# A change to a kernel

A Trainium2 kernel in Tile. Each change is traced through the code before it is run; then its result is given, and at the end why.

## The inputs

From the reference program:

~~~python
D_MODEL = 1024
BATCH = 1
SEQ = 256
DEPTH = 2
N_A_LAYERS = (DEPTH + 1) // 2
N_C_LAYERS = DEPTH // 2
D_FF = 4 * D_MODEL
EPS = 1e-6
NEG = -1e30
CONV_WIDTH = D_MODEL // 2
CONV_GROUPS = 8
CONV_K = 3
MLA_HEADS = 8
MLA_NOPE = 64
MLA_ROPE = 32
MLA_V = 64
MLA_KV_RANK = 256
MLA_Q_RANK = 3 * MLA_KV_RANK
ROPE_THETA = 10000.0
MLA_Q_BLOCK = 128
A_IN = 3 * CONV_WIDTH + MLA_Q_RANK + MLA_KV_RANK + MLA_ROPE
A_MIX = CONV_WIDTH + MLA_HEADS * MLA_V
NSA_HEADS = 16
NSA_GROUPS = 4
NSA_REP = NSA_HEADS // NSA_GROUPS
NSA_DH = 64
CMP_LEN = 32
CMP_STRIDE = 16
SLC_LEN = 64
N_SEL = 16
WINDOW = 512
NSA_Q_BLOCK = 32
FORCE_BONUS = 1e4
KV_W = NSA_GROUPS * NSA_DH
C_MIX = NSA_HEADS * NSA_DH
C_IN = C_MIX + 6 * KV_W + 3 * NSA_HEADS
kernel_name = "hybrid_shortconv_mla_nsa_trunk"
_drawn_inputs = setup_inputs
def setup_inputs(seed: int = 0) -> dict:
    key = jax.random.key(seed)
    ks = jax.random.split(key, 24)
    nA, nC, D = N_A_LAYERS, N_C_LAYERS, D_MODEL
    gain = lambda k, shape: 1.0 + _normal(k, shape, 0.05)
    return {
        "x": _normal(ks[0], (BATCH, SEQ, D), 1.0),
        "norm_mix_pre": gain(ks[1], (DEPTH, D)),
        "norm_mix_post": gain(ks[2], (DEPTH, D)),
        "norm_mlp_pre": gain(ks[3], (DEPTH, D)),
        "norm_mlp_post": gain(ks[4], (DEPTH, D)),
        "mlp_w1": _normal(ks[5], (DEPTH, D, D_FF), D ** -0.5),
        "mlp_w2": _normal(ks[6], (DEPTH, D_FF, D), D_FF ** -0.5),
        "a_w_in": _normal(ks[7], (nA, D, A_IN), D ** -0.5),
        "a_conv_w": _normal(ks[8], (nA, CONV_K, CONV_WIDTH), CONV_K ** -0.5),
        "a_q_norm": gain(ks[9], (nA, MLA_Q_RANK)),
        "a_w_q_up": _normal(ks[10], (nA, MLA_Q_RANK, MLA_HEADS * (MLA_NOPE + MLA_ROPE)), MLA_Q_RANK ** -0.5),
        "a_kv_norm": gain(ks[11], (nA, MLA_KV_RANK)),
        "a_w_kv_up": _normal(ks[12], (nA, MLA_KV_RANK, MLA_HEADS * (MLA_NOPE + MLA_V)), MLA_KV_RANK ** -0.5),
        "a_w_out": _normal(ks[13], (nA, A_MIX, D), A_MIX ** -0.5),
        "c_w_in": _normal(ks[14], (nC, D, C_IN), D ** -0.5),
        "c_cmp_pe_k": _normal(ks[15], (nC, CMP_LEN, NSA_DH), 0.1),
        "c_cmp_w1_k": _normal(ks[16], (nC, CMP_LEN, NSA_DH, NSA_DH), (CMP_LEN * NSA_DH) ** -0.5),
        "c_cmp_w2_k": _normal(ks[17], (nC, NSA_DH, NSA_DH), NSA_DH ** -0.5),
        "c_cmp_pe_v": _normal(ks[18], (nC, CMP_LEN, NSA_DH), 0.1),
        "c_cmp_w1_v": _normal(ks[19], (nC, CMP_LEN, NSA_DH, NSA_DH), (CMP_LEN * NSA_DH) ** -0.5),
        "c_cmp_w2_v": _normal(ks[20], (nC, NSA_DH, NSA_DH), NSA_DH ** -0.5),
        "c_w_out": _normal(ks[21], (nC, C_MIX, D), C_MIX ** -0.5),
    }
def setup_inputs(seed=0):
    import zlib
    import numpy as np
    out = dict(_drawn_inputs(seed))
    spreads = {}
    factors = {'a_q_norm': 7.798, 'a_kv_norm': 4.996, 'c_cmp_pe_k': 8.0}
    for name, (base, spread) in spreads.items():
        noise = np.random.default_rng([zlib.crc32(name.encode()), seed]).standard_normal(out[name].shape)
        drawn = base * np.exp(spread * noise) if base else spread * noise
        out[name] = __import__('jax').numpy.asarray(drawn.astype(out[name].dtype))
    for name, factor in factors.items():
        out[name] = (out[name] * factor).astype(out[name].dtype)
    return out
~~~

## The kernel

This version passes the check below. Parts that the changes do not touch are left out, as marked.

~~~python
import heapq
from contextlib import ExitStack
import numpy as np
import concourse.bass as bass
import concourse.tile as tile
from concourse import mybir
from concourse._compat import with_exitstack
F32 = mybir.dt.float32
F32R = mybir.dt.float32r
AF = mybir.ActivationFunctionType
OP = mybir.AluOpType
AX = mybir.AxisListType
PSUM = bass.MemoryType.PSUM
P = 128
S = 256
D = 1024
EPS = 1e-6
NEG = -1e30
BIG = 3e38
A_HEADS = 8
C_HEADS = 16
GRP = 4
# ... lines 23 to 27 left out
class Trunk:
    def __init__(self, ctx, tc, A, out):
        self.tc, self.nc, self.A, self.out = tc, tc.nc, A, out
        self.cp = ctx.enter_context(tc.tile_pool(name="consts", bufs=1))
        self.mp = ctx.enter_context(tc.tile_pool(name="main", bufs=1))
        self.wp = ctx.enter_context(tc.tile_pool(name="weights", bufs=1))
        self.pa = ctx.enter_context(tc.tile_pool(name="acc", bufs=2, space=PSUM))
        self.pt = ctx.enter_context(tc.tile_pool(name="trp", bufs=2, space=PSUM))
        self.pool_no = 0
        self.clk, self.pend, self.seq, self.busy = 0.0, [], 0, False
# ... lines 38 to 48 left out
    def defer(self, ns, fn):
        heapq.heappush(self.pend, (self.clk + ns, self.seq, fn))
        self.seq += 1
    def rxof(self, rx, t):
        self.need(lambda: rx[t] is not None)
        return rx[t]
# ... lines 55 to 60 left out
    def mm(self, ps, a, b, start, stop, passes=1):
        self.nc.tensor.matmul(ps, a, b, start=start, stop=stop)
        n = 1
        for d in b.shape[1:]:
            n *= d
        self.tick(passes * max(25.0, n / 2.4 + 2.5))
    def tr(self, dst, src):
        self.nc.tensor.transpose(dst, src, self.ident)
        self.tick(109.0)
    def tr_r(self, dst, src):
        self.nc.tensor.transpose(dst.bitcast(F32R), src, self.ident_r)
        self.tick(56.0)
    def mm3(self, ps, x, w, start, stop):
        (xh, xl), (wh, wl) = x, w
        self.mm(ps, xh, wh, start, False)
        self.mm(ps, xh, wl, False, False)
        self.mm(ps, xl, wh, False, stop)
# ... lines 78 to 80 left out
    def small(self, w, tag, bufs=4):
        return self.mp.tile([P, w], F32, name=tag, tag=tag, bufs=bufs)
    def scratch(self, tag):
        return self.mp.tile([P, 512], F32, name=tag, tag=tag, bufs={"sq": 1, "pst": 2}[tag])
    def trp(self):
        return self.pt.tile([P, 4, P], F32, name="tr", tag="tr", bufs=2)
    def rstd_of(self, ms, eps, name):
        nc = self.nc
        r = self.mp.tile([P, 1], F32, name=name, tag="rstd", bufs=8)
        e = self.small(1, "mse")
        if isinstance(ms, tuple):
            nc.vector.tensor_scalar(e, ms[0], ms[1], eps, OP.add, OP.add)
        else:
            nc.vector.tensor_scalar(e, ms, eps, None, OP.add)
        nc.gpsimd.tensor_tensor(r, e, self.mhalf, op=OP.pow)
        return r
    def open_extra(self):
        self.xs = ExitStack()
        self.xp = self.xs.enter_context(self.pool("extra", side="right"))
    def close_extra(self):
        self.xs.close()
    def chunk(self, ap, k, n, pool_hi=False, extra=False):
        nc = self.nc
        raw = self.wp.tile([P, 1024], F32, name="raw", tag="raw", bufs=4)[:, :k * n]
        nc.sync.dma_start(raw, ap)
        pool, tag, bufs = (self.xp, "x", XB) if extra else (self.wp, "w", WB)
        hi = pool.tile([P, 1024], F32R, name=tag + "hi", tag=tag + "hi", bufs=bufs)[:, :k * n]
        lo = pool.tile([P, 1024], F32R, name=tag + "lo", tag=tag + "lo", bufs=bufs)[:, :k * n]
        m = k * n // 2
        for i in range(2):
            sl = slice(i * m, (i + 1) * m)
            if pool_hi:
                nc.gpsimd.tensor_scalar(hi[:, sl], raw[:, sl], 1.0, 1.0, OP.mult, OP.mult)
            else:
                nc.scalar.activation(hi[:, sl], raw[:, sl], AF.Copy)
            nc.vector.tensor_tensor(lo[:, sl], raw[:, sl], hi[:, sl].bitcast(F32), op=OP.subtract)
        return hi.rearrange("p (k n) -> p k n", k=k), lo.rearrange("p (k n) -> p k n", k=k)
    def acc(self, i):
        return self.pa.tile([P, 512], F32, name=f"acc{i % 2}", tag=f"acc{i % 2}", bufs=2)
    def xslice(self, x, t, kt):
        self.need(lambda: x[t][kt // 4] is not None)
        h, l = x[t][kt // 4]
        return h[:, kt % 4, :], l[:, kt % 4, :]
    def kstep(self, ps, x, t, kt, w, i, first, last):
        self.mm3(ps, self.xslice(x, t, kt), (w[0][:, i, :], w[1][:, i, :]), first, last)
    def chunks(self, wname, j, cs, k, n, pool_hi=False, extra=0):
        return [self.chunk(self.A[wname][j, c], k, n, pool_hi, i < extra) for i, c in enumerate(cs)]
    def group(self, x, wname, j, nkt, n, epi, side, k=2, order=(0, 1), cs=None, major="t"):
        for _ in self.group_steps(x, wname, j, nkt, n, epi, side, k, order, cs, major):
            pass
    def group_steps(self, x, wname, j, nkt, n, epi, side, k=2, order=(0, 1), cs=None, major="t"):
        if cs is None:
            cs = self.chunks(wname, j, range(nkt // k), k, n)
        ps = {}
        if major == "t":
            seq = [(t, kt) for t in order for kt in range(nkt)]
        else:
            seq = [(t, c * k + i) for c in range(nkt // k) for t in order for i in range(k)]
        for t, kt in seq:
            if t not in ps:
                ps[t] = self.acc(side)[:, :n]
            self.kstep(ps[t], x, t, kt, cs[kt // k], kt % k, kt == 0, kt == nkt - 1)
            if kt == nkt - 1:
                epi(t, ps[t])
            yield
    def xt_tile(self, part):
        return self.mp.tile([P, 4, P], F32R, name="xt" + part, tag="xt" + part, bufs=4)
    def split_scaled(self, parts):
        with self.tc.high_priority():
            self.split_scaled_(parts)
    def split_scaled_(self, parts):
        nc = self.nc
        for hi, lo, src, gcol in parts:
# ... lines 154 to 168 stand in the diff
        for i in range(2):
            self.nc.scalar.activation(self.scratch("sq"), self.X[t][:, i * 512:(i + 1) * 512], AF.Square,
                                      scale=1.0 / 32.0, accum_out=ms[:, i:i + 1])
        return self.rstd_of((ms[:, 0:1], ms[:, 1:2]), EPS, "rx")
    def square_sum(self, ms, i, src):
        with self.tc.high_priority():
            self.nc.scalar.activation(self.scratch("sq"), src, AF.Square, scale=1.0 / 32.0, accum_out=ms[:, i:i + 1])
    def finish(self, *a):
        with self.tc.high_priority():
            self.finish_(*a)
    def finish_(self, t, accs, ms, gp, idx, x, rx):
        nc = self.nc
        r = self.rstd_of((ms[:, 0:1], ms[:, 1:2]), EPS, "rp")
        for i in range(2):
            sl = slice(i * 512, (i + 1) * 512)
            tmp = self.scratch("pst")
            nc.vector.scalar_tensor_tensor(tmp, accs[i], r, gp[:, sl], OP.mult, OP.mult)
            nc.vector.tensor_tensor(self.X[t][:, sl], self.X[t][:, sl], tmp, op=OP.add)
            if idx == 4:
# ... lines 188 to 194 stand in the diff
            self.defer(5500.0, norm)
    def gain_post(self, i):
        g = self.mp.tile([P, D], F32, name="gpost", tag="gpost", bufs=1)
        self.nc.sync.dma_start(g, self.A["gpost"][i:i + 1, :].to_broadcast([P, D]))
        return g
    def two_sided(self, x, wname, nkt, fin, k=2, tail=4, head=None, ahead=None):
        W = self.A[wname]
        ps = [[None, None], [None, None]]
        begun = set()
        if head is not None:
# ... lines 205 to 208 left out
        def steps(c, cg, t, w):
            if ps[cg][t] is None:
                ps[cg][t] = self.acc(cg)
            for i in range(k):
                kt = c * k + i
                self.kstep(ps[cg][t], x, t, kt, w, i, (cg, t) not in begun, kt == nkt - 1)
                begun.add((cg, t))
        body = (nkt - tail) // k
        for c in range(body):
            for cg in range(2):
                if cg == 0 and c < done:
                    continue
                w = self.chunk(W[cg, c], k, 512)
                for t in range(2):
                    steps(c, cg, t, w)
        cs = [(c, cg, self.chunk(W[cg, c], k, 512)) for cg in range(2) for c in range(body, nkt // k)]
        if ahead is not None:
            ahead()
        for t in range(2):
            ms = self.small(2, "ms")
            for c, cg, w in cs:
# ... lines 230 to 233 left out
    def w1_ahead(self, layer):
        self.open_extra()
        self.ahead = self.chunks(f"w1_{layer}", 0, range(4), 2, 512, extra=XB)
    def mlp(self, layer, x, rx, fin):
        nc, A = self.nc, self.A
        with self.pool("hid") as hp:
            gp = self.gain_post(2 * layer + 1)
            hid = [[None] * 8 for _ in range(2)]
            def epi_for(j):
                def epi(t, ps):
                    r = hp.tile([P, 512], F32, name="hr", tag="hr", bufs=2)
                    nc.scalar.activation(r, ps, AF.Relu, scale=self.rxof(rx, t))
                    s = hp.tile([P, 512], F32, name="hs", tag="hs", bufs=3)
                    nc.vector.tensor_tensor(s, r, r, op=OP.mult)
                    def later():
                        pt = self.trp()
                        for i in range(4):
                            self.tr(pt[:, i, :], s[:, i * P:(i + 1) * P])
                        h = hp.tile([P, 4, P], F32R, name=f"hh{t}_{j}")
                        l = hp.tile([P, 4, P], F32R, name=f"hl{t}_{j}")
                        nc.scalar.activation(h, pt, AF.Copy)
                        nc.vector.tensor_tensor(l, pt, h.bitcast(F32), op=OP.subtract)
                        hid[t][j] = (h, l)
                    self.defer(3500.0, later)
                return epi
            self.group(x, f"w1_{layer}", 0, 8, 512, epi_for(0), 0, cs=self.ahead)
            self.close_extra()
            for j in range(1, 8):
                self.group(x, f"w1_{layer}", j, 8, 512, epi_for(j), j)
            def ahead():
                self.open_extra()
                self.ahead = self.chunks("c_in", 0, range(4), 2, 512, extra=XB)
            self.two_sided(hid, f"w2_{layer}", 32, lambda t, accs, ms: fin(t, accs, ms, gp),
                           ahead=ahead if layer == 0 else None)
    def mixer_a(self, x, rx, fin):
        nc, A = self.nc, self.A
        with ExitStack() as st:
            lp = st.enter_context(self.pool("la"))
            pp = st.enter_context(self.pool("laps", space=PSUM))
            qs = [lp.tile([P, A_HEADS, 96], F32, name=f"qs{t}") for t in range(2)]
            ks = [lp.tile([P, A_HEADS, 96], F32, name=f"ks{t}") for t in range(2)]
            vs = [lp.tile([P, A_HEADS, 64], F32, name=f"vs{t}") for t in range(2)]
            krr = [lp.tile([P, 32], F32, name=f"krr{t}") for t in range(2)]
            kin = [lp.tile([P, 32], F32, name=f"kin{t}") for t in range(2)]
            gcs = [lp.tile([P, 512], F32, name=f"gcs{t}") for t in range(2)]
            gbs = [lp.tile([P, 512], F32, name=f"gbs{t}") for t in range(2)]
            rope_t = lp.tile([P, 2, 2, 16], F32, name="rope")
            mask = lp.tile([P, 256], F32, name="mask")
            uT = lp.tile([P, 4, 2 + S], F32, name="uT")
            cT = [[None, None], [None, None]]
# ... lines 284 to 323 stand in the diff
                def heads_t(src, dst, j, t, name):
                    def fn():
                        pt = self.trp()
                        for i in range(4):
                            self.tr(pt[:96, i, :], src[t][:, 4 * j + i, :])
                        d = dst[:, 4 * j:4 * j + 4, t * P:(t + 1) * P]
                        if t == 0:
                            nc.scalar.activation(d, pt[:96], AF.Copy)
                        else:
                            nc.vector.tensor_copy(d, pt[:96])
                        ready[name, j, t] = True
                    return fn
                def epi_q(j):
                    def epi(t, ps):
                        q4 = qs[t][:, 4 * j:4 * j + 4, :]
                        p4 = ps.rearrange("p (h d) -> p h d", h=4)
                        qr = lp.tile([P, 128], F32, name="qr", tag="qr", bufs=2).rearrange("p (h d) -> p h d", h=4)
                        nc.scalar.activation(qr, p4[:, :, 64:96], AF.Copy, scale=rq[t])
                        nc.scalar.activation(q4[:, :, 0:64], p4[:, :, 0:64], AF.Copy, scale=rq[t])
                        self.rope(q4[:, :, 64:96], qr, rope_t[:, t], 4)
                        self.defer(3500.0, heads_t(qs, qT, j, t, "q"))
                    return epi
                def epi_k(t, ps):
                    nc.scalar.activation(ks[t][:, :, 0:64], ps.rearrange("p (h d) -> p h d", h=8), AF.Copy,
                                         scale=rkv[t])
                    for j in range(2):
# ... lines 350 to 367 stand in the diff
            mla = [[ap.tile([P, 4, P], F32R, name=f"ml{c}{t}") for c in "hl"] for t in range(2)]
            yps = [None]
            def head_qk(h):
                pr = []
                for t in range(2):
                    self.need(lambda: ("q", h // 4, t) in ready and ("k", h // 4, t) in ready)
                    nk = (t + 1) * P
                    sp = pp.tile([P, 512], F32, name="sc", tag="sc", bufs=1)[:, :nk]
                    self.mm(sp, qT[:, h, t * P:(t + 1) * P], kT[:, h, :nk], True, True, 4)
                    nm = self.small(1, "nm")
                    pb = ap.tile([P, 256], F32, name="pb", tag="pb", bufs=4)[:, :nk]
                    nc.vector.tensor_tensor_reduce(pb, sp, mask[:, 256 - nk:], -1.0, BIG, OP.add, OP.min, nm)
                    sm = self.small(1, "sm")
                    nc.scalar.activation(pb, pb, AF.Exp, bias=nm, scale=-1.0, accum_out=sm)
                    rs = self.small(1, "rs")
                    nc.vector.reciprocal(rs, sm)
                    nc.gpsimd.tensor_scalar(pb, pb, rs, 1.0, OP.mult, OP.mult)
                    pr.append(pb)
                self.defer(3400.0, lambda: head_t(h, pr))
            def head_t(h, pr):
                ptp = self.trp()
                self.tr(ptp[:, 0, :], pr[0])
                self.tr(ptp[:, 1, :], pr[1][:, 0:128])
                self.tr(ptp[:, 2, :], pr[1][:, 128:256])
                psb = ap.tile([P, 384], F32, name="psb", tag="psb", bufs=2)
                nc.vector.tensor_copy(psb.rearrange("p (a b) -> p a b", a=3), ptp[:, 0:3, :])
                self.defer(1200.0, lambda: head_pv(h, psb))
            def head_pv(h, psb):
                if h % 2 == 0:
                    yps[0] = pp.tile([P, 512], F32, name="yp", tag="yp", bufs=1)[:, :256]
                y = yps[0]
                o = y[64 * (h % 2):64 * (h % 2) + 64, :]
                self.mm(o, vs[0][:, h, :], psb[:, 0:256], True, False, 4)
                self.mm(o[:, 128:256], vs[1][:, h, :], psb[:, 256:384], False, True, 4)
                if h % 2 == 1:
                    for t in range(2):
                        mh, ml = mla[t]
                        nc.scalar.activation(mh[:, h // 2, :], y[:, t * P:(t + 1) * P], AF.Copy)
                        nc.vector.tensor_tensor(ml[:, h // 2, :], y[:, t * P:(t + 1) * P],
                                                mh[:, h // 2, :].bitcast(F32), op=OP.subtract)
                if h == A_HEADS - 1:
# ... lines 409 to 416 stand in the diff
                def later():
                    pt = self.trp()
                    for i in range(4):
                        self.tr(pt[:, i, :], u[:, i * P:(i + 1) * P])
                    nc.scalar.activation(uT[:, :, 2 + t * P:2 + (t + 1) * P], pt, AF.Copy)
                self.defer(1500.0, later)
            self.group(x, "a_in", 2, 8, 512, epi_hv, 0)
            def epi_gb(t, ps):
                nc.scalar.activation(gbs[t], ps, AF.Copy, scale=self.rxof(rx, t))
                cv = ap.tile([P, 4, P], F32, name="cv", tag="cv", bufs=2)
                for i in range(4):
                    w = self.cols[:, 40 + 3 * i:43 + 3 * i]
# ... lines 429 to 431 left out
                    nc.vector.scalar_tensor_tensor(a, u[1], w[:, 1:2], a, OP.mult, OP.add)
                    nc.vector.scalar_tensor_tensor(a, u[2], w[:, 2:3], a, OP.mult, OP.add)
                def later():
# ... lines 435 to 437 left out
                    for i in range(4):
                        self.tr(pt[:, i, :], gbs[t][:, i * P:(i + 1) * P])
                    nc.vector.tensor_tensor(cv, pt, cv, op=OP.mult)
                    nc.scalar.activation(mh, cv, AF.Copy)
                    nc.vector.tensor_tensor(ml, cv, mh.bitcast(F32), op=OP.subtract)
                    mixT[t][1] = (mh, ml)
                self.defer(1500.0, later)
            self.group(x, "a_in", 3, 8, 512, epi_gb, 1)
            gp = self.gain_post(0)
            self.two_sided(mixT, "a_out", 8, lambda t, accs, ms: fin(t, accs, ms, gp), ahead=lambda: self.w1_ahead(0))
    def rope(self, dst, src, tab, h):
# ... lines 449 to 452 left out
        x1, x2 = src[:, :, 0:16], src[:, :, 16:32]
# ... lines 454 to 458 left out
        nc.vector.tensor_tensor(dst[:, :, 16:32], dst[:, :, 16:32], a[:, :, 16:32], op=OP.add)
    def compress_blocks(self, pool, pp, z, tok, t):
        nc = self.nc
        pt = self.trp()
        for g in range(GRP):
            self.tr(pt[:, g, :], tok[:, g, :])
        nc.scalar.activation(z[0:64, 0:4, t * P:(t + 1) * P], pt[0:64], AF.Copy)
        lo = max(t * P - 1, 0)
        nc.vector.tensor_copy(z[64:128, 0:4, lo:(t + 1) * P - 1], pt[64:128, :, 1 - t:])
    def compress(self, pool, pp, z, w1, name, hout):
        nc = self.nc
        ph = pp.tile([P, 512], F32, name="sc", tag="sc", bufs=2)
        for i in range(16):
            self.mm(ph[0:64, 0:75], w1[:, i, :], z[:, :, 2 * i:2 * i + 225:16], i == 0, i == 15, 4)
# ... lines 473 to 475 left out
        nc.vector.tensor_scalar(xx, ph[0:64, 0:60], b, None, OP.add)
        y = pool.tile([64, 60], F32, name=name + "y")
        nc.vector.tensor_tensor(y, xx, xx, op=OP.mult)
        nc.vector.tensor_scalar(y, y, 0.044715, 1.0, OP.mult, OP.add)
        nc.vector.tensor_tensor(y, y, xx, op=OP.mult)
        nc.scalar.activation(y, y, AF.Exp, scale=-2.0 * 0.7978845608028654)
        nc.vector.tensor_scalar(y, y, 1.0, None, OP.add)
        nc.vector.reciprocal(y, y)
        hout(xx.rearrange("p (g n) -> p g n", g=GRP), y.rearrange("p (g n) -> p g n", g=GRP))
    def mixer_c(self, x, rx, fin):
        nc, A = self.nc, self.A
        with ExitStack() as st:
            lp = st.enter_context(self.pool("ca"))
            pp = st.enter_context(self.pool("caps", space=PSUM))
            cbias = lp.tile([P, 2, C_HEADS, 16], F32, name="cbias")
            has = lp.tile([P, 2], F32, name="has")
# ... lines 492 to 501 left out
            qT = [[lp.tile([P, 4, P], F32R, name=f"qT{t}{j}") for j in range(4)] for t in range(2)]
# ... lines 503 to 505 left out
            def rq_of(t):
                if rq[t] is None:
                    rq[t] = self.mp.tile([P, 1], F32, name=f"rq8{t}")
                    nc.vector.tensor_scalar(rq[t], self.rxof(rx, t), 0.125, None, OP.mult)
                return rq[t]
            with self.pool("cmp") as kp:
# ... lines 512 to 517 left out
                hv = kp.tile([64, GRP, 3, 16], F32, name="hv")
                nc.gpsimd.memset(hv, 0.0)
                left = [0]
                def epi_c(t, ps):
                    src = ps.rearrange("p (b d) -> p b d", b=8)[:, :, None, :].to_broadcast([P, 8, 2, 64])
                    nc.scalar.activation(tok[t].rearrange("p b (c d) -> p b c d", c=2), src, AF.Copy, scale=self.rxof(rx, t))
                    for i in range(2):
                        def fn(i=i):
                            self.compress_blocks(kp, pp, z[i], tok[t][:, 4 * i:4 * i + 4, :], t)
                            if t == 1:
                                self.defer(1500.0, lambda: fold(i))
                        self.defer(2200.0 + 700.0 * i, fn)
# ... lines 530 to 542 left out
                    ph = pp.tile([P, 512], F32, name="sc", tag="sc", bufs=2)
# ... lines 544 to 549 left out
                def last_v():
                    ph = pp.tile([P, 512], F32, name="sc", tag="sc", bufs=2)
# ... lines 552 to 554 left out
                    for par in range(2):
                        dst = vcs.rearrange("p (a b) d -> p a b d", b=2)[:, :, par, 64 * par:64 * par + 64]
                        src = ph[0:48, 0:256].rearrange("p (a b d) -> p a b d", a=2, b=2)[:, :, par, :]
# ... lines 558 to 560 left out
                def epi_k(t, ps):
# ... lines 562 to 577 left out
                    for i, (src, dst) in enumerate(((h, kTh), (l, kTl))):
                        for br in range(2):
                            self.defer(2200.0 + 1200.0 * i + 600.0 * br,
                                       lambda src=src, dst=dst, br=br: later(src, dst, br))
                def epi_v(br):
# ... lines 583 to 601 left out
                cs = self.ahead
# ... lines 603 to 617 left out
            def epi_q(j):
                def epi(t, ps):
                    q8 = qp.tile([P, 8, P], F32R, name="q8", tag="q8", bufs=1)
                    p8 = ps.rearrange("p (h d) -> p h d", h=8)
                    r = rq_of(t)
                    nc.scalar.activation(q8[:, :, 0:64], p8, AF.Copy, scale=r)
                    nc.vector.scalar_tensor_tensor(q8[:, :, 64:128], p8, r, q8[:, :, 0:64].bitcast(F32),
                                                   OP.mult, OP.subtract)
                    def later(i):
                        pt = self.trp()
                        for r in range(4):
                            self.tr_r(pt[:, r, :], q8[:, 4 * i + r, :])
                        nc.scalar.activation(qT[t][2 * j + i], pt, AF.Copy)
                        got.add((2 * j + i, t))
                    for i in range(2):
                        self.defer(1800.0 + 600.0 * i, lambda i=i: later(i))
                return epi
# ... lines 635 to 638 left out
            def out_steps():
                cs = self.chunks("c_out", 0, range(2), 2, 512, True)
# ... lines 641 to 661 left out
            def head_qk(gp, g, t, r):
                self.need(lambda: (g, t) in got)
                if (g, "b") not in biases:
                    b = biases[g, "b"] = qp.tile([P, REP, 256], F32, name="bias", tag="bias", bufs=2)
                    nc.sync.dma_start(b, A["bias"][:, g])
                bias = biases[g, "b"]
                h, nk = 4 * g + r, (t + 1) * P
                nb = t + 1
                sp = pp.tile([P, 512], F32, name="sc", tag="sc", bufs=2)[:, :2 * nk]
                for i, k in enumerate((kTh, kTl)):
                    self.mm(sp, qT[t][g][:, r, :], k[:, g, :, 0:nb, :].rearrange("p a b c -> p a (b c)"),
                            i == 0, i == 1)
                pb = qp.tile([P, 2 * nk], F32, name=f"pbn{t}", tag=f"pbn{t}", bufs=4)
                nm, sm, cf = self.small(2, "nm2"), self.small(2, "sm2"), self.small(2, "cf2")
                for br in range(2):
                    sl = slice(br * nk, (br + 1) * nk)
                    nc.vector.tensor_tensor_reduce(pb[:, sl], sp[:, sl], bias[:, r, 256 - nk:], -1.0, BIG,
                                                   OP.add, OP.min, nm[:, br:br + 1])
                    nc.scalar.activation(pb[:, sl], pb[:, sl], AF.Exp, bias=nm[:, br:br + 1], scale=-1.0,
                                         accum_out=sm[:, br:br + 1])
                nc.vector.reciprocal(sm, sm)
                nc.vector.tensor_tensor(cf, gates[t][:, 1:3, h], sm, op=OP.mult)
                for br in range(2):
                    sl = slice(br * nk, (br + 1) * nk)
                    nc.gpsimd.tensor_scalar(pb[:, sl], pb[:, sl], cf[:, br:br + 1], 1.0, OP.mult, OP.mult)
                return pb
            def head_t(gp, g, t, r, pb):
# ... lines 689 to 694 left out
                for b in range(n):
                    self.tr(pt[:, b, :], pb[:, b * P:(b + 1) * P])
                nc.scalar.activation(ph[:, :, r, :], pt[:, 0:n, :], AF.Copy)
                nc.vector.tensor_tensor(pl[:, :, r, :], pt[:, 0:n, :], ph[:, :, r, :].bitcast(F32), op=OP.subtract)
            def unit_pv(gp, g, t):
# ... lines 700 to 702 left out
                for b in range(2 * nb):
                    br, kb = b // nb, b % nb
                    vs = slice(par * P, (par + 1) * P)
# ... lines 706 to 708 left out
                mms.append((vcs[:, g, :], ("ptc", g, t)))
                for i, (a, b) in enumerate(mms):
                    pvq.append((gp, g, t, a, b, par == 0 and i == 0, par == 1 and i == len(mms) - 1))
            def pv(n):
                for _ in range(min(n, len(pvq))):
# ... lines 714 to 718 left out
                    self.mm(yps[gp, t], a, b, first, last)
                    if last:
# ... lines 721 to 723 left out
                        nc.scalar.activation(m2, y, AF.Copy)
# ... lines 725 to 730 left out
            for i, hd in enumerate(seq):
                if hd is not None:
                    gp, g, t, r = hd
                    if g % 2 == 0 and t == 1 and r == 0:
                        if gp == 1:
                            while fills[0] is not None:
                                fill(0, 650.0)
                            credit[0] = 0.0
                        for tt in (1, 0):
                            self.need(lambda: (2 * gp, tt) in got and (2 * gp + 1, tt) in got)
                            fns += self.cmp_scores(qp, pp, qT[tt], kc, cbias[:, tt], gates[tt], gp, tt, ptc)
                    prob[i] = head_qk(*hd)
                pv(4 if hd is not None else 8)
# ... lines 744 to 752 left out
                if 0 <= j < len(heads):
                    head_t(*heads[j], prob.pop(j))
                    if heads[j][3] == REP - 1:
                        late.append(heads[j][:3])
# ... lines 757 to 759 left out
            while fills[1] is not None:
# ... lines 761 to 764 left out
    def cmp_scores(self, qp, pp, qT, kc, cbias, gates, gp, t, ptc):
        nc = self.nc
        sp = pp.tile([P, 512], F32, name="sc", tag="sc", bufs=2)
        for h in range(8):
            g, r = 2 * gp + h // 4, h % 4
            self.mm(sp[:, h * 32:(h + 1) * 32], qT[g][:, r, :], kc[:, g].rearrange("p c n -> p (c n)"), True, True, 4)
        s3 = qp.tile([P, 8, 16], F32, name="cs3", tag="cs3", bufs=2)
        nc.vector.tensor_reduce(s3, sp[:, 0:256].rearrange("p (h c n) -> p h n c", h=8, c=2), AX.X, OP.add)
        nc.vector.tensor_tensor(s3, s3, cbias[:, 8 * gp:8 * gp + 8, :], op=OP.add)
        m = self.small(8, "cmx")
        nc.vector.tensor_reduce(m, s3, AX.X, OP.max)
        nc.vector.tensor_tensor(s3, s3, m[:, :, None].to_broadcast([P, 8, 16]), op=OP.subtract)
        nc.scalar.activation(s3, s3, AF.Exp)
        z = self.small(8, "csm")
        nc.vector.tensor_reduce(z, s3, AX.X, OP.add)
# ... lines 780 to 783 left out
        nc.scalar.activation(pc[:, :, 0:3:2, :], s3[:, :, None, :].to_broadcast([P, 8, 2, 16]), AF.Copy)
        nc.vector.tensor_tensor(pc[:, :, 1, :], s3, pc[:, :, 0, :].bitcast(F32), op=OP.subtract)
        def later(i):
# ... lines 787 to 790 left out
            nc.scalar.activation(o.rearrange("p (a b) -> p a b", a=4), pt[0:48], AF.Copy)
            ptc[2 * gp + i, t] = o
        return [lambda i=i: later(i) for i in range(2)]
    def start(self, x):
        nc, A = self.nc, self.A
        W = A["a_in"]
        cs = []
        with self.pool("init") as ip:
            raws = [ip.tile([P, 8, P], F32, name=f"x0{t}") for t in range(2)]
            def part(t, q):
                nc.sync.dma_start(raws[t][:, 4 * q:4 * q + 4, :], A["xT"][t, :, 4 * q:4 * q + 4, :])
                h, l = self.xt_tile("h"), self.xt_tile("l")
                self.split_scaled_([(h[:, i, :], l[:, i, :], raws[t][:, 4 * q + i, :],
# ... lines 804 to 815 stand in the diff
            self.rx0[t] = self.xnorm(t)
        nc.sync.dma_start(self.ident, A["ident"])
        nc.scalar.activation(self.ident_r, self.ident, AF.Copy)
        return cs
    def run(self):
        nc, A = self.nc, self.A
        self.ident = self.cp.tile([P, P], F32, name="ident")
        self.ident_r = self.cp.tile([P, P], F32R, name="ident_r")
# ... lines 824 to 829 stand in the diff
        self.rx0 = rx
        with self.tc.manual_schedule(engines={mybir.EngineType.PE}):
            for layer in range(2):
                for part in range(2):
                    idx = 2 * layer + part + 1
                    nx, nrx = [[None, None], [None, None]], [None, None]
                    def fin(t, accs, ms, gp, idx=idx, nx=nx, nrx=nrx):
                        self.finish(t, accs, ms, gp, idx, nx, nrx)
                    if part == 1:
                        self.mlp(layer, x, rx, fin)
                    elif layer == 0:
                        self.mixer_a(x, rx, fin)
                    else:
                        self.mixer_c(x, rx, fin)
                    x, rx = nx, nrx
@with_exitstack
def trunk(ctx: ExitStack, tc: tile.TileContext, A, out):
    Trunk(ctx, tc, A, out).run()
def _rows(w, k, n):
    K, N = w.shape
    r = w.reshape(K // (P * k), k, P, N // n, n).transpose(3, 0, 2, 1, 4)
    return np.ascontiguousarray(r.reshape(N // n, K // (P * k), P, k * n))
def _columns(v):
    return v.reshape(-1, P).T
def _pack(i):
    f = np.float32
# ... lines 856 to 860 left out
    a["cols"] = np.concatenate(
        [_columns(i["norm_mix_pre"][0]), _columns(i["norm_mlp_pre"][0]), _columns(i["norm_mix_pre"][1]),
         _columns(i["norm_mlp_pre"][1]), _columns(i["a_q_norm"][0]), _columns(i["a_kv_norm"][0]), cw], axis=1)
    a["gpost"] = np.stack([i["norm_mix_post"][0], i["norm_mlp_post"][0], i["norm_mix_post"][1],
                           i["norm_mlp_post"][1]])
    a["ident"] = np.eye(P, dtype=f)
    for l in range(2):
        a[f"w1_{l}"] = _rows(i["mlp_w1"][l], 2, 512)
        a[f"w2_{l}"] = _rows(i["mlp_w2"][l], 2, 512)
# ... lines 870 to 876 stand in the diff
    kv = i["a_w_kv_up"][0].reshape(256, 8, 2, 64).transpose(0, 2, 1, 3).reshape(256, 1024)
    a["a_kv"] = _rows(kv, 2, 512)
    wo = i["a_w_out"][0]
    a["a_out"] = _rows(np.concatenate([wo[512:], wo[:512]], axis=0), 2, 512)
    w = i["c_w_in"][0]
    q, kvs, gts = w[:, 0:1024], w[:, 1024:2560].reshape(D, 6, 256), w[:, 2560:2608]
    order = [kvs[:, j] for j in (0, 1, 2, 4)]
    a["c_in"] = _rows(np.concatenate(order + [q], axis=1), 2, 512)
    a["c_v0"] = _rows(np.concatenate([kvs[:, 3], gts], axis=1), 2, 304)
    a["c_v1"] = _rows(kvs[:, 5], 4, 256)
    wo = i["c_w_out"][0].reshape(2, 2, 4, 64, D).transpose(0, 2, 1, 3, 4).reshape(D, D)
    a["c_out"] = _rows(wo, 2, 512)
    for n in "kv":
        a["cw1_" + n] = i["c_cmp_w1_" + n][0].reshape(16, 2, 64, 64).transpose(1, 2, 0, 3).reshape(P, 16, 64)
        pe = np.zeros((P, 256), f)
        pe[:, 0:32:2] = i["c_cmp_pe_" + n][0].reshape(16, 2, 64).transpose(1, 2, 0).reshape(P, 16)
        a["pe_" + n] = pe
    a["w2k"] = np.concatenate([i["c_cmp_w2_k"][0]] * 2, axis=1)
    a["w2v"] = i["c_cmp_w2_v"][0]
    pos = np.arange(S, dtype=f)
    inv = (f(10000.0) ** (-np.arange(16, dtype=f) / f(16))).astype(f)
    ang = pos[:, None] * inv[None, :]
    rope = np.stack([np.cos(ang), np.sin(ang)], axis=1).astype(f)
    a["rope"] = rope.reshape(2, P, 2, 16).transpose(1, 0, 2, 3)
    qi, ki = np.arange(P)[:, None], np.arange(256)[None, :] - P
    live = ki <= qi
    a["mask"] = np.where(live, 0.0, NEG).astype(f)
    slopes = (2.0 ** (-8.0 * np.arange(1, C_HEADS + 1) / C_HEADS)).astype(f)
    dist = (qi - ki).astype(f)
    bias = np.where(live[:, None, :], -(slopes[None, :, None] * dist[:, None, :]), f(NEG)).astype(f)
    a["bias"] = bias.reshape(P, GRP, REP, 256)
    n = np.arange(16)
    centre = (n * 16 + 15.5).astype(f)
    t = np.arange(S)
# ... lines 911 to 913 left out
    cb = np.where(ok[:, None, :], cb, f(NEG)).astype(f)
# ... lines 915 to 917 left out
    return {k: np.ascontiguousarray(v) for k, v in a.items()}
def kernel(**inputs):
    import concourse.bacc as bacc
    from concourse.bass_utils import run_bass_kernel_spmd
    packed = _pack({k: np.asarray(v) for k, v in inputs.items()})
    nc = bacc.Bacc("TRN2", target_bir_lowering=False, num_devices=1)
    A, arrays = {}, {}
    for k, v in packed.items():
        arrays["in_" + k] = v
        A[k] = nc.dram_tensor("in_" + k, v.shape, mybir.dt.from_np(v.dtype), kind="ExternalInput").ap()
    out = nc.dram_tensor("out_0", (S, D), F32, kind="ExternalOutput").ap()
    with tile.TileContext(nc) as tc:
        trunk(tc, A, out)
    r = run_bass_kernel_spmd(nc, [arrays], core_ids=[0])
    return r.results[0]["out_0"].reshape(1, S, D)
~~~

## The check

Each version is built for the chip and then run in the instruction-level simulator with its race detector on. The run must end, and the outputs must be finite and agree with the reference within bounds. A version can fail by a data race, a semaphore race, a deadlock, NaN or inf, wrong values, a read of memory that it has not written, or a refusal by the build. The simulator fills memory that was never written with NaN and refuses most reads of bytes that still belong to an earlier tile. Tile gives a tile its slot at its first write; tiles of one tag take their slots in the order in which the code first writes them, while other ready work may be reordered; a deadlock over slots is found when the kernel is built. The race detector takes semaphore waits and drains, with what follows from them, as order. Queue order serves between TensorE's matmuls and transposes, except in the row-tile case below; on another engine it does not order a compute instruction's write after an earlier compute instruction's read, whatever the distance. It also counts as data races, when nothing orders them, two engines on one PSUM bank and 32-partition quadrant, reads included; two matmuls from different row tiles of one tiling mode into one bank and quadrant; and two Pool instructions in which different Q7 cores both read or both write the same 16 partitions, the cores being counted from each operand's start partition. A wait on an engine's compute instruction covers its earlier compute instructions. Most reads of SBUF or PSUM bytes last written under another tensor's name are refused, padding included.

## Change 1, to the kernel above

~~~diff
--- before.py
+++ after.py
@@ -154,15 +154,13 @@
             nc.scalar.activation(hi, src, AF.Copy, scale=gcol)
         for hi, lo, src, gcol in parts:
             nc.vector.scalar_tensor_tensor(lo, src, gcol, hi.bitcast(F32), OP.mult, OP.subtract)
-    def transposed(self, src, q, gcols, res, new=None):
+    def transposed(self, src, gcols, res, q, new=None, n=4):
         new = new or self.xt_tile
         h, l = new("h"), new("l")
         ps = self.trp()
-        for i in range(4):
-            kt = 4 * q + i
-            self.tr(ps[:, i, :], src[:, kt * P:(kt + 1) * P])
-        self.split_scaled([(h[:, i, :], l[:, i, :], ps[:, i, :], gcols[:, 4 * q + i:4 * q + i + 1])
-                           for i in range(4)])
+        for i in range(n):
+            self.tr(ps[:, i, :], src[:, i * P:(i + 1) * P])
+        self.split_scaled([(h[:, i, :], l[:, i, :], ps[:, i, :], gcols[:, i:i + 1]) for i in range(n)])
         res[q] = (h, l)
     def xnorm(self, t):
         ms = self.small(2, "ms")
@@ -188,7 +186,7 @@
                 nc.sync.dma_start(self.out[t * P:(t + 1) * P, sl], self.X[t][:, sl])
             else:
                 self.defer(3600.0 + 1300.0 * i, lambda i=i: self.transposed(
-                    self.X[t], i, self.cols[:, 8 * idx:8 * idx + 8], x[t]))
+                    self.X[t][:, 512 * i:512 * i + 512], self.cols[:, 8 * idx + 4 * i:8 * idx + 4 * i + 4], x[t], i))
         if idx < 4:
             def norm():
                 rx[t] = self.xnorm(t)
@@ -284,40 +282,39 @@
             rq, rkv = [None, None], [None, None]
             nc.gpsimd.memset(uT[:, :, 0:2], 0.0)
             with self.pool("lc") as cpool:
-                cqs = [cpool.tile([P, 1024], F32, name=f"cqs{t}") for t in range(2)]
+                cqs = [cpool.tile([P, 768], F32, name=f"cqs{t}") for t in range(2)]
+                ckvs = [cpool.tile([P, 256], F32, name=f"ckvs{t}") for t in range(2)]
                 cms = [cpool.tile([P, 4], F32, name=f"cms{t}") for t in range(2)]
+                ckvT = [[None], [None]]
                 seen = [0]
-                def ctile(part):
-                    seen[0] += 1
-                    return cpool.tile([P, 4, P], F32R, name=f"ct{part}{seen[0]}")
+                def ctile(n):
+                    def new(part):
+                        seen[0] += 1
+                        return cpool.tile([P, n, P], F32R, name=f"ct{part}{seen[0]}")
+                    return new
+                def epi_gc(t, ps):
+                    nc.scalar.activation(gcs[t], ps, AF.Copy, scale=self.rxof(rx, t))
+                def epi_kv(t, ps):
+                    nc.scalar.activation(ckvs[t], ps, AF.Copy, scale=self.rxof(rx, t))
+                    nc.scalar.activation(self.scratch("sq")[:, :256], ckvs[t], AF.Square, scale=1.0 / 16.0,
+                                         accum_out=cms[t][:, 2:3])
+                    self.defer(1300.0, lambda: self.transposed(ckvs[t], self.cols[:, 38:40], ckvT[t], 0, ctile(2), 2))
+                    rkv[t] = self.rstd_of(cms[t][:, 2:3], EPS, "rkv")
                 def epi_a(t, ps):
                     nc.scalar.activation(cqs[t][:, 0:512], ps, AF.Copy, scale=self.rxof(rx, t))
                     nc.scalar.activation(self.scratch("sq"), cqs[t][:, 0:512], AF.Square,
                                          scale=(96.0 / 768.0) ** 0.5, accum_out=cms[t][:, 0:1])
-                    self.defer(1500.0, lambda: self.transposed(cqs[t], 0, self.cols[:, 32:40], cT[t], ctile))
+                    self.defer(1500.0, lambda: self.transposed(cqs[t], self.cols[:, 32:36], cT[t], 0, ctile(4)))
                 def epi_b(t, ps):
                     nc.scalar.activation(cqs[t][:, 512:768], ps[:, 0:256], AF.Copy, scale=self.rxof(rx, t))
                     nc.scalar.activation(kin[t], ps[:, 256:288], AF.Copy, scale=self.rxof(rx, t))
+                    self.defer(1500.0, lambda: self.transposed(cqs[t][:, 512:], self.cols[:, 36:38], cT[t], 1,
+                                                               ctile(2), 2))
                     nc.scalar.activation(self.scratch("sq")[:, :256], cqs[t][:, 512:768], AF.Square,
                                          scale=(96.0 / 768.0) ** 0.5, accum_out=cms[t][:, 1:2])
                     rq[t] = self.rstd_of((cms[t][:, 0:1], cms[t][:, 1:2]), 96.0 * EPS, "rq")
                     self.rope(krr[t][:, None, :], kin[t][:, None, :], rope_t[:, t], 1)
                     nc.gpsimd.tensor_copy(ks[t][:, :, 64:96], krr[t][:, None, :].to_broadcast([P, A_HEADS, 32]))
-                def epi_c(t, ps):
-                    nc.scalar.activation(cqs[t][:, 768:1024], ps, AF.Copy, scale=self.rxof(rx, t))
-                    nc.scalar.activation(self.scratch("sq")[:, :256], cqs[t][:, 768:1024], AF.Square,
-                                         scale=1.0 / 16.0, accum_out=cms[t][:, 2:3])
-                    self.defer(1500.0, lambda: self.transposed(cqs[t], 1, self.cols[:, 32:40], cT[t], ctile))
-                    rkv[t] = self.rstd_of(cms[t][:, 2:3], EPS, "rkv")
-                def epi_gc(t, ps):
-                    nc.scalar.activation(gcs[t], ps, AF.Copy, scale=self.rxof(rx, t))
-                cs = self.start(x)
-                nc.sync.dma_start(rope_t, A["rope"])
-                nc.sync.dma_start(mask, A["mask"])
-                self.group(x, "a_in", 0, 8, 512, epi_a, 0, cs=cs, major="c")
-                self.group(x, "a_b", 0, 8, 288, epi_b, 1)
-                self.group(x, "a_c", 0, 8, 256, epi_c, 0, k=4)
-                ap = None
                 qT = lp.tile([96, A_HEADS, S], F32, name="qT")
                 kT = lp.tile([96, A_HEADS, S], F32, name="kT")
                 ready = {}
@@ -350,18 +347,20 @@
                         self.defer(2500.0 + 1000.0 * j, heads_t(ks, kT, j, t, "k"))
                 def epi_v(t, ps):
                     nc.vector.tensor_scalar(vs[t], ps.rearrange("p (h d) -> p h d", h=8), rkv[t], None, OP.mult)
-                class Late:
-                    def __init__(self, of, part):
-                        self.of, self.part = of, part
-                    def __getitem__(self, i):
-                        p = self.of[1]
-                        return None if p is None else (p[0][:, self.part], p[1][:, self.part])
-                ckv = [Late(cT[t], slice(2, 4)) for t in range(2)]
-                kvs = [self.chunks("a_kv", j, [0], 2, 512) for j in range(1)]
-                self.group(ckv, "a_kv", 0, 2, 512, epi_k, 1, cs=kvs[0])
-                self.group(cT, "a_qup", 0, 6, 384, epi_q(0), 0)
-                self.group(cT, "a_qup", 1, 6, 384, epi_q(1), 1)
-                self.group(ckv, "a_kv", 1, 2, 512, epi_v, 0)
+                self.open_extra()
+                cs = self.start(x)
+                c2 = self.chunks("a_c", 0, range(2), 4, 256, extra=2)
+                nc.sync.dma_start(rope_t, A["rope"])
+                nc.sync.dma_start(mask, A["mask"])
+                self.group(x, "a_in", 0, 8, 512, epi_gc, 1, cs=cs, major="c")
+                self.group(x, "a_c", 0, 8, 256, epi_kv, 0, k=4, cs=c2)
+                self.close_extra()
+                self.group(x, "a_in", 1, 8, 512, epi_a, 1)
+                self.group(ckvT, "a_kv", 0, 2, 512, epi_k, 0)
+                self.group(x, "a_b", 0, 8, 288, epi_b, 1)
+                self.group(ckvT, "a_kv", 1, 2, 512, epi_v, 0)
+                self.group(cT, "a_qup", 0, 6, 384, epi_q(0), 1)
+                self.group(cT, "a_qup", 1, 6, 384, epi_q(1), 0)
             ap = st.enter_context(self.pool("lat"))
             self.ap = ap
             mixT = [[None, None], [None, None]]
@@ -409,8 +408,7 @@
                     for t in range(2):
                         mixT[t][0] = mla[t]
             for h in range(A_HEADS):
-                self.defer(2500.0 + 3000.0 * h, lambda h=h: head_qk(h))
-            self.group(x, "a_in", 1, 8, 512, epi_gc, 1)
+                self.defer(500.0 + 3000.0 * h, lambda h=h: head_qk(h))
             def epi_hv(t, ps):
                 u = ap.tile([P, 512], F32, name="cu", tag="cu", bufs=2)
                 nc.vector.scalar_tensor_tensor(u, ps, self.rxof(rx, t), gcs[t], OP.mult, OP.mult)
@@ -804,12 +802,12 @@
                                     self.cols[:, 4 * q + i:4 * q + i + 1]) for i in range(4)])
                 x[t][q] = (h, l)
             part(0, 0)
-            cs.append(self.chunk(W[0, 0], 2, 512))
+            cs.append(self.chunk(W[0, 0], 2, 512, pool_hi=True))
             part(1, 0)
-            cs.append(self.chunk(W[0, 1], 2, 512))
+            cs.append(self.chunk(W[0, 1], 2, 512, pool_hi=True))
             part(0, 1)
             part(1, 1)
-            cs.append(self.chunk(W[0, 2], 2, 512))
+            cs.append(self.chunk(W[0, 2], 2, 512, extra=True))
             cs.append(self.chunk(W[0, 3], 2, 512))
         for t in range(2):
             nc.sync.dma_start(self.X[t], A["x"][t * P:(t + 1) * P, :])
@@ -824,6 +822,7 @@
         self.cols = self.cp.tile([P, 52], F32, name="cols")
         self.mhalf = self.cp.tile([P, 1], F32, name="mhalf")
         nc.vector.memset(self.mhalf, -0.5)
+        nc.scalar.activation(self.small(1, "warm"), self.mhalf, AF.Exp)
         nc.sync.dma_start(self.cols, A["cols"])
         self.X = [self.mp.tile([P, D], F32, name=f"X{t}") for t in range(2)]
         x, rx = [[None, None], [None, None]], [None, None]
@@ -870,7 +869,7 @@
     w = i["a_w_in"][0]
     gb, gc, hv = w[:, 0:512], w[:, 512:1024], w[:, 1024:1536]
     cq, ckv, kr = w[:, 1536:2304], w[:, 2304:2560], w[:, 2560:2592]
-    a["a_in"] = _rows(np.concatenate([cq[:, :512], gc, hv, gb], axis=1), 2, 512)
+    a["a_in"] = _rows(np.concatenate([gc, cq[:, :512], hv, gb], axis=1), 2, 512)
     a["a_b"] = _rows(np.concatenate([cq[:, 512:], kr], axis=1), 2, 288)
     a["a_c"] = _rows(ckv, 4, 256)
     a["a_qup"] = _rows(i["a_w_q_up"][0], 2, 384)
~~~

### Trace

1. The diff, hunk by hunk.
 - `transposed`: new signature `(src, gcols, res, q, new=None, n=4)`. Source and gain are now sliced by the caller, and `n` blocks go through one `tr` PSUM tile.
 - `finish_`: the call passes 512 columns of `X[t]` and four gain columns.
 - `mixer_a`, pool `lc`: `cqs` goes from 1024 to 768 columns; new are `ckvs`, `ckvT` and a sized `ctile(n)`. `epi_c` becomes `epi_kv`, `epi_gc` moves, and `epi_b` gains its own transpose.
 - `mixer_a`, group order: `Late` goes. `extra` opens, then come `start`, gc, kv-in, q-in, kv-up 0, `a_b`, kv-up 1 and two q-up groups. Sides acc1, acc0 alternate.
 - Heads: `head_qk` is deferred by 500 instead of 2500, and the gc group goes from there.
 - `start`: two chunks are rounded on Pool and one is placed in `extra`.
 - `run`: a warm-up `Exp` writes a `small` tile `warm`.
 - `_pack`: the first two column blocks of `a_in` swap.

2. Gain columns and indices. `cols` holds four times 8 pre-norm columns (0 to 31), then 768/128 = 6 query columns (32 to 37), then 2 kv columns (38, 39). The new slices 32:36, 36:38 and 38:40 match. `xslice` takes `x[t][kt // 4]` and `kt % 4`: for q-up, kt 4 and 5 give tile 1, blocks 0 and 1, which are the two blocks of `ctile(2)`. For `ckvT`, kt 0 and 1 give tile 0. In `finish_`, i = 1 gives `X[:, 512:1024]` with columns 8·idx+4 to 8·idx+8, as before. These close.

3. Weight order. `_rows` now has gc at j = 0 and cq[:512] at j = 1, with hv at 2 and gb at 3. The groups run `a_in` 0 with `epi_gc` and `a_in` 1 with `epi_a`; `start` loads `W[0, …]`, which is gc. That agrees.

4. Extra pool. `open_extra` precedes `start`, so `self.xp` exists. Three chunks go there: `W[0, 2]` and the two of `a_c`. `XB` stands in lines left out. With `XB` = 2, the third extra chunk waits for the matmuls of `W[0, 2]`, which need only x and chunks written earlier; no cycle appears. `close_extra` follows the kv-in group that last reads them, and `w1_ahead` opens a new one later.

5. Space. `lc` plus `init` is 6144 + 2048 + 16384 + 8192 bytes plus `cms`, about 32.8 KB, now beside `extra`. Later `lat` stands beside `extra` with at least 23.5 KB printed and more in lines left out. `WB` and `XB` are not printed, so the total cannot be formed.

6. Pool rounding and the warm-up. `gpsimd.tensor_scalar(hi, raw, …)` reads and writes SBUF, and Pool reaches SBUF. The warm `Exp` reads `mhalf` after its `memset`, and nothing reads its output. Both close.

7. Accumulators. Each group takes two tiles of one tag with `bufs=2`, and the epilogue of each is issued when its last matmul is. qup 1 and hv both use side 0: hv for t = 0 waits for `epi_q(1)` of t = 0, whose two ACT reads need `rq[0]`, already computed. No cycle.

8. Scalars used by moved epilogues. `rkv[t]` is set in `epi_kv`, before `epi_k` and `epi_v`. `rq[t]` is set in `epi_b` from `cms[t][:, 0:1]` (written in `epi_a`, earlier) and `[:, 1:2]`, before `epi_q`. `gcs` is written before `epi_hv`. These close.

9. Who writes `ks` before it is read? Two writers: `epi_k` writes `ks[t][:, :, 0:64]`, and `epi_b` writes the rope part, `nc.gpsimd.tensor_copy(ks[t][:, :, 64:96], …)`. The reader is `heads_t(ks, kT, j, t, "k")`: `self.tr(pt[:96, i, :], src[t][:, 4 * j + i, :])`, all 96 columns. In the old order `a_b` ran before the kv-up group, so both writers were issued first. In the new order `self.group(ckvT, "a_kv", 0, …, epi_k, 0)` stands before `self.group(x, "a_b", …, epi_b, 1)`. Can the reader be issued before `epi_b`?

10. By hand with the kernel's own clock. Let `epi_k(0)` run at T. It defers its two `heads_t` by 2500 and 3500.
 - kv-up 0, t = 1: 2 ksteps of 3 matmuls at 512/2.4 + 2.5 = 215.8, so 1295; `epi_k(1)` runs near T + 1295.
 - `a_b`, t = 0: 8 ksteps of 3 matmuls at 288/2.4 + 2.5 = 122.5, so 2940; `epi_b(0)` runs no earlier than about T + 4235.
 - `a_b`, t = 1: `epi_b(1)` near T + 7175.
 The t = 0 readers are due at T + 2500 and T + 3500; those for t = 1 are due at T + 3795 and T + 4795. Every one falls due before its `epi_b`. Transposes issued in between tick the same clock, which does not make `epi_b` come sooner relative to the matmuls left.

11. Does anything hold the reader back? `heads_t` contains no `need`; it takes `self.trp()` and transposes at once. `ready[name, j, t]` is set by the reader and guards only `head_qk`. The body of `tick` is left out, but `defer` keys the entry at `self.clk + ns`, and the constants are delays after which the function is issued. Reading it otherwise would leave the delays without meaning. The engine schedule of PE is manual, so those transposes stand ahead of the remaining `a_b` matmuls.

12. Could dependency tracking still put the copy first? Dependencies come from the access history as the instructions are traced. At the transpose, columns 64:96 have no earlier write, so there is no read-after-write edge. The later Pool copy instead becomes a write after that read. It therefore waits for the transpose on every schedule.

13. What do those bytes hold? `ks` lies in pool `la`, the first SBUF pool opened after the constant, main and weight pools, and `init`, `lc` and `extra` open while it is live. No earlier tile has had its bytes, so columns 64:96 were never written and hold the simulator's NaN fill. The transpose carries them into `kT` rows 64 to 95, and `head_qk` contracts over all 96 rows, so every score would be NaN if the run got that far.

14. Weighing. Layout, gains, weights and accumulators close; space is open but unprovable. The read of `ks[t][:, :, 64:96]` before `epi_b` writes it is certain under the printed delays and is met early, in the key transposes. The forecast is a read of memory never written; the same fault seen by its fill would be called NaN on the way, which is the nearest other label.

Verdict before the run: it reads memory that it has not written, or goes out of bounds (chance of passing: 4 in 100).

### Result

The version produced NaN or inf.

~~~text
NonfiniteError: tr_559 has 16384 nan elements, 33.33333333333333%
~~~

## Trying a fix

Steps 9 to 13 found it. `tr_559` with 16384 NaNs at one third means 49152 elements, the `pt[:96]` of 4·128 columns in `heads_t`; the NaN third is 32 rows of 512, those of `ks[t][:, :, 64:96]`. `a_b` must precede kv-up 0.

~~~diff
--- before.py
+++ after.py
@@ -357,6 +357,6 @@
                 self.close_extra()
                 self.group(x, "a_in", 1, 8, 512, epi_a, 1)
-                self.group(ckvT, "a_kv", 0, 2, 512, epi_k, 0)
-                self.group(x, "a_b", 0, 8, 288, epi_b, 1)
+                self.group(x, "a_b", 0, 8, 288, epi_b, 0)
+                self.group(ckvT, "a_kv", 0, 2, 512, epi_k, 1)
                 self.group(ckvT, "a_kv", 1, 2, 512, epi_v, 0)
                 self.group(cT, "a_qup", 0, 6, 384, epi_q(0), 1)
~~~

Both `epi_b` calls now trace the Pool copy into `ks` before any `epi_k` defers a key transpose, so each transpose waits for written bytes. Swapping the two sides keeps accumulator tags alternating, and pools and tile counts stay as they built. `rq`, `rkv`, `cT` and `ckvT` are still set before use. What remains is a second fault hidden behind the NaN, or a slot cycle through the left-out `WB`; both look unlikely. Chance of passing: 88 in 100.

The patched version passed the check.

The pass confirms that running `a_b` before kv-up 0 closes the fault, and the check finds no second one behind it; it was not run on a chip. This cures it, giving up kv-up 0's place ahead of `a_b`. "`a_b` must precede kv-up 0" is too strong: deferring the key `heads_t` from `epi_b` would keep that order. Nor does 49152 alone "mean" `pt[:96]`: the three blocks of `head_t` have as many elements.

## Why change 1 failed

The rule comes from the code: every byte of a tile that an instruction reads must have its writer traced before that read, or no read-after-write edge exists. Before the change, `a_b` stood before the kv-up group, so the rope copy was traced before any deferred key transpose. A chip would be harmed: the keys' rope rows would hold whatever bytes lay there.

The trace in hindsight. The cause was found; step 9 raised it, and steps 10 and 12 decided it. Step 10's times recount: 1295, 4235 and 7175, against readers at 2500, 3500, 3795 and 4795. Step 14 misses: "The forecast is a read of memory never written"; the run reported NaN in a `tr` tile, which the step named as the next possibility and step 13 as the fill. Step 11 rested on the left-out body of `tick`, and step 13 on the left-out pool code; the NaN result and the patched version's pass support both. The open space total of step 5 did not stop either build.

To carry over. When a change reorders groups whose epilogues fill different columns of one tile, check that the deferred reader of the whole tile is issued only after the epilogue that now runs last.
